# A change to a kernel

A Trainium2 kernel in Tile. Each change is traced through the code before it is run; then its result is given, and at the end why.

## The inputs

From the reference program:

~~~python
D_MODEL = 1024
BATCH = 1
SEQ = 512
DEPTH = 1
PLE_DIM = 256
MIX_WIDTH = D_MODEL
ATTN_WIDTH = MIX_WIDTH // 2
SGU_WIDTH = MIX_WIDTH - ATTN_WIDTH
HEAD_DIM = 64
N_ATTN_HEADS = ATTN_WIDTH // HEAD_DIM
N_SGU_GROUPS = 4
SGU_GROUP_DIM = SGU_WIDTH // N_SGU_GROUPS
SGU_CHUNK = 128
DILATION_PAIRS = ((128, 1), (512, 4), (2048, 16))
QBLK = 128
D_FF = ((8 * D_MODEL + 3 * 256 - 1) // (3 * 256)) * 256
PROJ_COLS = 3 * ATTN_WIDTH + 2 * SGU_WIDTH
EPS = 1e-6
NEG = -1e30
DEPTH_2 = 2
N_MIXERS = 2
N_A_LAYERS = (DEPTH_2 + 1) // 2
N_B_LAYERS = DEPTH_2 // 2
Q_BLOCK = 128
SB_HEADS = 16
SB_HEAD_DIM = D_MODEL // SB_HEADS
DSA_HEADS = 16
DSA_LATENT = 128
DSA_V_DIM = D_MODEL // DSA_HEADS
IDX_HEADS = 8
IDX_DIM = 64
TOPK_MAX = 256
DSA_IN = DSA_HEADS * DSA_LATENT + DSA_LATENT + IDX_HEADS * IDX_DIM + IDX_DIM + IDX_HEADS
NUM_BUCKETS = 32
MAX_DISTANCE = 128
FFN_DIM = 2816
CONV_W = 3
RMS_EPS = 1e-6
NEG_2 = -1e30
_drawn_inputs = setup_inputs
def setup_inputs(seed=0):
    out = dict(first_inputs(seed))
    for name, value in second_inputs(seed + 1).items():
        if name != "x":
            out[name + "_2"] = value
    return out
def setup_inputs(seed=0):
    import zlib
    import numpy as np
    out = dict(_drawn_inputs(seed))
    spreads = {}
    factors = {'sgu_ln_g': 3.478,
     'sgu_ln_b': 6.822,
     'b_pe_gate': 8.0,
     'ada_b_2': 6.372,
     'norm_mix_2': 6.356,
     'norm_ffn_2': 4.896,
     'dsa_q_norm_2': 8.0,
     'dsa_k_norm_2': 8.0,
     'rel_bias_2': 5.067,
     'ffn_conv_b_2': 8.0}
    for name, (base, spread) in spreads.items():
        noise = np.random.default_rng([zlib.crc32(name.encode()), seed]).standard_normal(out[name].shape)
        drawn = base * np.exp(spread * noise) if base else spread * noise
        out[name] = __import__('jax').numpy.asarray(drawn.astype(out[name].dtype))
    for name, factor in factors.items():
        out[name] = (out[name] * factor).astype(out[name].dtype)
    return out
~~~

## The kernel

This version passes the check below. Parts that the changes do not touch are left out, as marked.

~~~python
import math
from contextlib import ExitStack
import concourse.bass as bass
import concourse.tile as tile
from concourse import mybir
F32 = mybir.dt.float32
F32R = mybir.dt.float32r
BF16 = mybir.dt.bfloat16
AF = mybir.ActivationFunctionType
ALU = mybir.AluOpType
PSUM = bass.MemoryType.PSUM
P = 128
S = 512
NB = S // P
D = 1024
KD = D // P
# ... lines 17 to 19 left out
NEG = -1e30
SENT = -3.0e38
TOPK = 128
AH, SBH, DH, IH = 8, 16, 16, 8
# ... lines 24 to 37 left out
def t5_buckets():
    out = []
    for n in range(S):
        if n < 16:
            out.append(n)
        else:
            v = 16 + int(math.log(n / 16) / math.log(128 / 16) * 16)
            out.append(min(v, 31))
    return out
class K:
    def __init__(self, tc, a, stop=99):
# ... lines 49 to 57 stand in the diff
        raw = self.t(self.wp, [P, UNIT], F32, "raw", bufs=4)
        nc.sync.dma_start(raw[:, :n], src[:, :n])
        out, c = [], 0
        for w in widths:
            hi = self.t(self.wp, [P, 512], F32R, "whi", bufs=7)
            lo = self.t(self.wp, [P, 512], F32R, "wlo", bufs=7)
            nc.scalar.copy(hi[:, :w], raw[:, c:c + w])
            (eng or nc.vector).tensor_sub(lo[:, :w], raw[:, c:c + w], hi[:, :w].bitcast(F32))
            out.append((hi, lo))
# ... lines 67 to 73 stand in the diff
    def units(self, srcs):
        nc = self.nc
        raws, out = [], [[] for _ in srcs]
        for src in srcs:
            raws.append(self.t(self.wp, [P, UNIT], F32, "raw", bufs=4))
            nc.sync.dma_start(raws[-1], src)
        for j in range(2):
            for raw, o in zip(raws, out):
                hi = self.t(self.wp, [P, 512], F32R, "whi", bufs=7)
                lo = self.t(self.wp, [P, 512], F32R, "wlo", bufs=7)
                part = raw[:, j * 512:(j + 1) * 512]
                nc.scalar.copy(hi, part)
                nc.vector.tensor_sub(lo, part, hi.bitcast(F32))
# ... lines 87 to 100 stand in the diff
            if k % 2 == 0:
                w = self.unit(srcs[k // 2])
            hi, lo = w[k % 2]
# ... lines 104 to 109 stand in the diff
        self.turn = (self.turn + 1) % 5
        return self.bank("sc" if self.turn > 2 else "mm")
    def mm_ps(self):
        return self.bank("mm")
    def sc_ps(self):
        return self.bank("sc")
    def tr_ps(self):
        return self.t(self.pp, [P, 2, S], F32, "tt", bufs=1)[:, 0, :]
    def four(self):
        return [self.bank("mm"), self.bank("mm"), self.bank("mm"), self.bank("po")]
    def add_square(self, acc, src, pool=None, tag="acc", eng=None):
        if acc is None:
            return self.square(src, self.t(pool or self.sp, [P, S], F32, tag, bufs=1))
        (eng or self.nc.gpsimd).tensor_add(acc, acc, self.square(src))
        return acc
    def square(self, src, out=None):
        sq = self.t(self.sp, [P, S], F32, "sq", bufs=2) if out is None else out
        self.nc.scalar.activation(sq, src, AF.Square)
        return sq
    def rsqrt(self, x, tag="rc", bufs=3, scale=1.0, pool=None):
# ... lines 130 to 141 left out
        if scale != 1.0:
            nc.vector.tensor_scalar(z, z, scale, None, op0=ALU.mult)
        return z
    def stats(self, src, ones, out=None):
        rc = self.norm_cols(src, ones)
        return rc, self.norm_rows(rc, out)
    def norm_cols(self, src, ones):
# ... lines 149 to 155 stand in the diff
        nc.gpsimd.tensor_tensor(rc, ms, self.mhalf[:, :NB], op=ALU.pow)
        return rc
    def norm_rows(self, rc, out=None):
# ... lines 159 to 165 stand in the diff
        if out == "bc":
            R = self.t(self.cp, [P, D], F32, "bc", bufs=1)[:, :S]
        else:
            R = self.t(self.sp, [P, S], F32, "R", bufs=1) if out is None else out
        nc.vector.tensor_copy(R, pb)
        return R
    def split(self, src, i, kind="h", pool=None):
        pool = pool or self.xp
        hi = self.t(pool, [P, S], F32R, f"{kind}h{i}", bufs=1)
        lo = self.t(pool, [P, S], F32R, f"{kind}l{i}", bufs=1)
        self.nc.scalar.copy(hi, src)
        self.nc.vector.tensor_sub(lo, src, hi.bitcast(F32))
        return hi, lo
    def split_scaled(self, src, col, i, kind="h", pool=None):
        pool = pool or self.xp
        tags = (f"hl{2 * i}", f"hl{2 * i + 1}") if kind == "hl" else (f"{kind}h{i}", f"{kind}l{i}")
        hi, lo = (self.t(pool, [P, S], F32R, tag, bufs=1) for tag in tags)
        self.nc.scalar.activation(hi, src, AF.Copy, scale=col)
        self.nc.vector.scalar_tensor_tensor(lo, src, col, hi.bitcast(F32), op0=ALU.mult, op1=ALU.subtract)
        return hi, lo
    def col(self, name, i=0):
        c = COLS[name] + i
        return self.consts[:, c:c + 1]
    def build(self):
        tc, nc, a = self.tc, self.nc, self.a
        with ExitStack() as ctx:
            cp = ctx.enter_context(tc.tile_pool(name="const", bufs=1))
            self.wp = ctx.enter_context(tc.tile_pool(name="w", bufs=1))
            self.xp = ctx.enter_context(tc.tile_pool(name="x", bufs=1))
            self.sp = ctx.enter_context(tc.tile_pool(name="small", bufs=1))
            self.dp = ctx.enter_context(tc.tile_pool(name="dram", bufs=1, space=bass.MemoryType.DRAM))
            self.pp = ctx.enter_context(tc.tile_pool(name="banks", bufs=1, space=PSUM))
            self.cp = cp
            X = [self.t(self.xp, [P, S], F32, f"X{k}") for k in range(KD)]
# ... lines 200 to 225 left out
            X, M, R = self.mixer_a(X)
# ... lines 227 to 247 left out
    def mixer_a(self, X):
        tc, nc, a = self.tc, self.nc, self.a
        xs = []
        def take(k):
            if k:
                nc.sync.dma_start(X[k], a["x"][:, k])
            xs.append(self.split_scaled(X[k], self.col("ln_pre_mix", k), k))
            return xs[k]
        with ExitStack() as ctx:
            mp = ctx.enter_context(tc.tile_pool(name="mixa", bufs=1))
            gctx = ctx.enter_context(ExitStack())
            pm2 = gctx.enter_context(tc.tile_pool(name="gate", bufs=1))
# ... lines 260 to 279 left out
            onesr = self.t(pm2, [1, P], F32, "onesr")
            nc.vector.memset(onesr, 1.0)
            lnb = self.t(pm2, [P, P], F32, "lnb")
            nc.scalar.dma_start(lnb, a["sgu_ln_b"].to_broadcast([P, P]))
            zt, mv = [], self.t(pm2, [P, 16, 2], F32, "mv")
            for tb in range(NB):
                z = self.t(pm2, [P, 512], F32, f"z{tb}")
                nc.scalar.activation(z, pz[tb], AF.Gelu_apprx_tanh, scale=rc0[:, tb:tb + 1])
                for g in range(4):
                    st = self.t(pm2, [P, 6], F32, "bnst", bufs=4)
                    nc.vector.bn_stats(st, z[:, g * P:(g + 1) * P])
                    nc.vector.bn_aggr(mv[:, tb * 4 + g, :], st)
                zt.append(z)
            lnr = self.t(pm2, [P, 16], F32, "lnr")
            nc.vector.tensor_scalar(lnr, mv[:, :, 1], EPS, None, op0=ALU.add)
            lnr2 = self.rsqrt(lnr, "lnr2", 1, pool=pm2)
# ... lines 296 to 303 stand in the diff
                for g in range(4):
                    gs, c = slice(g * P, (g + 1) * P), tb * 4 + g
                    nc.vector.tensor_scalar(zt[tb][:, gs], zt[tb][:, gs], mv[:, c, 0:1], lnr2[:, c:c + 1],
                                            op0=ALU.subtract, op1=ALU.mult)
            sacc, ms = None, [None] * 8
            for g in range(4):
                pu = self.mm_ps()
                self.slabs([pu], [self.unit(w0[4 + g])], xs)
                u = self.t(pm2, [P, S], F32, "u", bufs=2)
                nc.vector.tensor_mul(u, pu, R0)
# ... lines 314 to 320 stand in the diff
                                               pmx.rearrange("p (b i) -> p b i", b=NB), self.col("sgu_ln_g"),
                                               RB[:, g:g + 1, :].to_broadcast([P, NB, P]), op0=ALU.mult, op1=ALU.add)
                nc.vector.tensor_mul(u, u, m)
                ms[4 + g] = self.split_scaled(u, self.col("sgu_out_norm", g), 4 + g, "m", mp)
                sacc = self.add_square(sacc, u, mp, "sacc")
            dist, base = self.dilated_bias(pm2, mp)
            gctx.close()
            at = ctx.enter_context(tc.tile_pool(name="atta", bufs=1))
            qs = [self.t(at, [P, 2, S], F32R, f"qs{b}") for b in range(2)]
            self.rel_bias(at)
# ... lines 331 to 388 stand in the diff
                macc = self.add_square(macc, M[n], eng=nc.vector if n == 7 else None)
                if n:
                    nc.scalar.mul(M[n - 1], M[n - 1], self.col("ln_post_mix", n - 1))
# ... lines 392 to 419 stand in the diff
            f = self.t(self.sp, [P, S], F32, "sq", bufs=2)
            nc.vector.scalar_tensor_tensor(f, src, scale, R, op0=ALU.mult, op1=ALU.mult)
            src, scale = f, 1.0
        for h in range(2):
            hs, other = slice(h * 64, h * 64 + 64), slice(64 - h * 64, 128 - h * 64)
            nc.scalar.activation(out[hs, h, :], src[hs], AF.Copy, scale=scale)
            nc.vector.scalar_tensor_tensor(out[other, h, :], src[hs], scale, out[hs, h, :].bitcast(F32),
                                           op0=ALU.mult, op1=ALU.subtract)
    def stack_k(self, pool, src, R=None):
# ... lines 429 to 434 left out
        for h in range(2):
            hs, other = slice(h * 64, h * 64 + 64), slice(64 - h * 64, 128 - h * 64)
            nc.scalar.copy(k[hs, h, 0, :], src[hs])
            nc.vector.tensor_sub(k[hs, h, 1, :], src[hs], k[hs, h, 0, :].bitcast(F32))
            nc.sync.dma_start(k[other, h].bitcast(F32), k[hs, h].bitcast(F32))
        return k
# ... lines 441 to 447 stand in the diff
    def dilated_bias(self, pool, keep):
        nc = self.nc
        dist = self.t(keep, [P, S], F32, "dist")
        nc.gpsimd.iota(dist, pattern=[[-1, S]], base=S - P, channel_multiplier=1, allow_small_or_imprecise_dtypes=True)
        cnt = self.t(pool, [P, S], F32, "cnt")
        nc.vector.memset(cnt, 0.0)
        nc.vector.tensor_scalar(cnt, dist, 128.0, None, op0=ALU.is_le)
# ... lines 455 to 462 left out
        base = self.t(keep, [P, S], F32, "lbase")
        t2 = self.t(pool, [P, S], F32, "lt2")
        nc.vector.tensor_scalar(base, cnt, 0.0, 1e30, op0=ALU.is_equal, op1=ALU.mult)
# ... lines 466 to 468 left out
        nc.gpsimd.affine_select(base, base, pattern=[[-1, S]], compare_op=ALU.is_ge, fill=1e30,
                                base=S - P, channel_multiplier=1)
        return dist, base
    def softmax(self, pool, sb, nm, L, sign):
        nc = self.nc
        e = self.t(pool, [P, L], F32, f"A{L}", bufs=4)
        den = self.t(pool, [P, 1], F32, "den", bufs=3)
        nc.scalar.activation(e, sb[:, :L], AF.Exp, bias=nm, scale=sign, accum_out=den)
        rd = self.t(pool, [P, 1], F32, "rd", bufs=2)
        nc.vector.reciprocal(rd, den)
        nc.vector.tensor_scalar(e, e, rd, None, op0=ALU.mult)
# ... lines 480 to 497 stand in the diff
        with tc.tile_pool(name="ffn", bufs=1) as fp:
            ps = self.four()
            w = self.units([a["w_gate_up"][i] for i in range(4)])
            for k in range(KD):
                self.post(X, M, R, k)
                xs.append(self.split_scaled(X[k], self.col("ln_pre_ffn", k), k))
            self.slabs(ps, w, xs)
            for k in range(KD):
                acc = self.add_square(acc, X[k])
            _, R = self.stats(acc, self.ones1k)
# ... lines 508 to 574 left out
        ps = self.any_ps()
# ... lines 576 to 583 left out
        for _ in range(n):
            next(self.ada, None)
    def dots(self, jobs):
        nc, raw = self.nc, None
        for i, (src, row, out) in enumerate(jobs):
# ... lines 589 to 592 left out
    def ada_steps(self, l):
        nc, a = self.nc, self.a
        cb = self.broadcast_row(bass.AP(tensor=self.c_row.tensor, offset=self.c_row.offset, ap=[[0, P], [1, D]]))
        mod = self.mod[l]
        yield from self.dots([(a["ada_w"][l, f], cb, mod[:, f:f + 1]) for f in range(48)])
        c = COLS[f"ada_b{l}"]
        nc.vector.tensor_add(mod, mod, self.consts[:, c:c + 48])
        for j, norm in enumerate(("norm_mix", "norm_ffn")):
            c = COLS[f"{norm}{l}"]
# ... lines 602 to 608 stand in the diff
        nc.sync.dma_start(flat, rows)
        for j in range(2):
            b = 2 * l + j
            sh = self.broadcast_row(bass.AP(tensor=flat.tensor, offset=flat.offset + 24 * j * P, ap=[[0, P], [1, D]]))
            yield from self.dots([(a["w_first"][b, i], sh, self.bsh[b][:, i:i + 1]) for i in range(4)])
# ... lines 614 to 625 left out
    def enter(self, X, b, ws):
        nc = self.nc
        pss = [self.bank("mm"), self.bank("mm"), self.bank("sc"), self.bank("po")]
        w = self.units(ws)
        self.slabs(pss, w, self.xd, ks=range(0, 2))
        rc = self.norm_cols(self.acc, self.ones1k)
        self.slabs(pss, w, self.xd, ks=range(2, 4))
        R = self.norm_rows(rc)
        self.slabs(pss, w, self.xd, ks=range(4, KD))
# ... lines 635 to 641 left out
        mod, sh = self.mod[b // 2], 24 * (b % 2)
        def operand(pool, tag):
            xs = []
            for k in range(KD):
                hi = self.t(self.xp, [P, S], F32R, f"hh{k}", bufs=1)
                lo = self.t(self.xp, [P, S], F32R, f"hl{k}", bufs=1)
# ... lines 648 to 650 left out
                nc.scalar.copy(hi, f)
                nc.vector.tensor_sub(lo, f, hi.bitcast(F32))
                xs.append((hi, lo))
            return xs
        return slab, operand
    def project(self, X, src, ms, l, gate, b):
        state = {}
# ... lines 658 to 676 stand in the diff
            w = a["sb_w_in"]
            slab, operand = self.enter(X, 0, [w[8 + i] for i in range(4)])
            identb = self.t(mp, [P, P], BF16, "identb")
            nc.vector.tensor_copy(identb, self.ident)
            dmask = self.t(mp, [P, S], F32, "keep", bufs=2)[:, :P]
            nc.vector.memset(dmask, 0.0)
            nc.gpsimd.affine_select(dmask, dmask, pattern=[[-1, P]], compare_op=ALU.is_gt, fill=NEG, base=0, channel_multiplier=1)
            dmaskb = self.t(mp, [P, P], BF16, "dmaskb")
            nc.vector.tensor_copy(dmaskb, dmask)
            zero = self.t(mp, [P, 1], F32, "zero")
            nc.vector.memset(zero, 0.0)
            V = [self.t(mp, [P, 1024], F32, f"v{tb}") for tb in range(NB)]
            qs, ks = [self.t(mp, [P, 2, S], F32R, f"qs{b}") for b in range(2)], {}
            def take(i, j, src):
                if j == 0:
                    self.stack_q(qs[i % 2], src, 0.125)
                else:
                    ks[i] = self.stack_k(mp, src)
            xs = operand(mp, lambda k: f"mh{k}" if k < 6 else f"ml{k - 6}")
# ... lines 696 to 744 stand in the diff
    def ffn_conv(self, X, l):
        tc, nc, a = self.tc, self.nc, self.a
        with tc.tile_pool(name="ffn", bufs=1) as fp:
            w = a["ffn_w_up"][l]
# ... lines 749 to 751 left out
            xs = operand(fp, lambda k: f"Hh{14 + k}")
# ... lines 753 to 778 left out
    def mixer_dsa(self, X):
        tc, nc, a = self.tc, self.nc, self.a
        with ExitStack() as ctx:
            Tw = self.Tw
            mp = ctx.enter_context(tc.tile_pool(name="dsa", bufs=1))
# ... lines 784 to 804 left out
            for h in range(2):
                hs = slice(h * 64, h * 64 + 64)
                nc.scalar.copy(ki[hs, 0, 0, :], pk[0:64])
                if h == 0:
                    nc.vector.tensor_sub(ki[hs, 0, 1, :], pk[0:64], ki[hs, 0, 0, :].bitcast(F32))
                else:
                    nc.scalar.copy(ki[hs, 0, 1, :], ki[0:64, 0, 1, :].bitcast(F32))
            wiT = self.t(mp, [P, S], F32, "Th", bufs=2)[:IH]
# ... lines 813 to 819 stand in the diff
            for qb in range(1, NB):
                L = (qb + 1) * P
                isc = self.t(mp, [P, L], F32, f"isc{qb}")
                for h in range(IH):
                    ps = self.sc_ps()
                    self.stacked(ps, qi[h // 2], ki, h % 2, qb)
# ... lines 826 to 832 left out
                nc.gpsimd.affine_select(isc[:, L - P:L], isc[:, L - P:L], pattern=[[-1, P]], compare_op=ALU.is_ge,
                                        fill=NEG, base=0, channel_multiplier=1)
                work[qb] = isc
            def rounds(n):
                for _ in range(n):
                    for qb in range(1, NB):
                        L = (qb + 1) * P
                        m8 = self.t(mp, [P, 8], F32, "m8", bufs=8)
                        nc.vector.max(m8, work[qb][:, :L])
                        nc.vector.match_replace(work[qb][:, :L], m8, work[qb][:, :L], SENT)
            ones32 = self.t(mp, [P, 32], F32, "ones32")
            nc.vector.memset(ones32, 1.0 / DH / 8)
# ... lines 845 to 875 stand in the diff
            nc.vector.tensor_mul(gg, self.col("dsa_q_norm"), self.col("dsa_k_norm"))
            kn = self.t(mp, [P, S], F32, "kn")
            nc.vector.scalar_tensor_tensor(kn, lat, gg, Rk, op0=ALU.mult, op1=ALU.mult)
            lh = self.t(mp, [P, S], F32R, "q14")
            ll = self.t(mp, [P, S], F32R, "q15")
            nc.scalar.copy(lh, lat)
            nc.vector.tensor_sub(ll, lat, lh.bitcast(F32))
            wu = self.unit(a["dsa_w_uv"])
            V = [self.t(mp, [P, 1024], F32, f"v{tb}") for tb in range(NB)]
            for half in range(2):
                for tb in range(NB):
                    ts = slice(tb * P, (tb + 1) * P)
                    ps = self.mm_ps()
# ... lines 889 to 896 stand in the diff
                if qb == 0:
                    pk_ = self.t(mp, [P, L], F32, "pick0")
                    nc.vector.memset(pk_, 0.0)
                else:
                    pk_ = work[qb]
                    nc.vector.tensor_scalar(pk_[:, :L], work[qb][:, :L], SENT, NEG, op0=ALU.not_equal, op1=ALU.mult)
                nc.gpsimd.affine_select(pk_[:, L - P:L], pk_[:, L - P:L], pattern=[[-1, P]], compare_op=ALU.is_ge,
# ... lines 904 to 940 stand in the diff
        rb = self.t(self.cp, [DH, 32], F32, "rb")
        nc.gpsimd.dma_start(rb, a["rel_bias"])
        row = self.t(pool, [P, 2, S], F32, "AT", bufs=2).rearrange("p a b -> p (a b)")[:DH]
        b = t5_buckets()
# ... lines 945 to 953 left out
        self.Tw = self.dp.tile([DH, 1024], F32, name="Tw", tag="Tw")
# ... lines 955 to 988 left out
    last = w[:, 2688:2760].reshape(KD, P, 72).transpose(1, 0, 2).reshape(1, P, 576)
    last = np.concatenate([last, np.zeros((1, P, 448), np.float32)], 2)
# ... lines 991 to 998 left out
    sb, ds, up = i["sb_w_in_2"][0], i["dsa_w_in_2"][0], i["ffn_w_up_2"]
# ... lines 1000 to 1007 left out
    parts = {
        "norm_mix0": i["norm_mix_2"][0], "norm_mix1": i["norm_mix_2"][1],
        "norm_ffn0": i["norm_ffn_2"][0], "norm_ffn1": i["norm_ffn_2"][1],
        "dsa_q_norm": i["dsa_q_norm_2"], "dsa_k_norm": i["dsa_k_norm_2"],
        "ada_b0": i["ada_b_2"][0], "ada_b1": i["ada_b_2"][1],
    }
# ... lines 1014 to 1016 left out
def kernel(_stop=99, **inputs):
# ... lines 1018 to 1021 left out
    arrays, args = {}, {}
    for name, v in lay_out(inputs).items():
        arrays[f"in_{name}"] = v
        args[name] = nc.dram_tensor(f"in_{name}", v.shape, mybir.dt.from_np(v.dtype), kind="ExternalInput").ap()
# ... lines 1026 to 1031 left out
~~~

## The check

Each version is built for the chip and then run in the instruction-level simulator with its race detector on. The run must end, and the outputs must be finite and agree with the reference within bounds. A version can fail by a data race, a semaphore race, a deadlock, NaN or inf, wrong values, a read of memory that it has not written, or a refusal by the build. The simulator fills memory that was never written with NaN and refuses most reads of bytes that still belong to an earlier tile. Tile gives a tile its slot at its first write; tiles of one tag take their slots in the order in which the code first writes them, while other ready work may be reordered; a deadlock over slots is found when the kernel is built.

## Change 1, to the kernel above

~~~diff
--- before.py
+++ after.py
@@ -49,9 +49,23 @@
         self.tc, self.nc, self.a, self.stop = tc, tc.nc, a, stop
         self.n = 0
         self.turn = 0
+        self.last = None
     def t(self, pool, shape, dt=F32, tag="t", bufs=None):
         self.n += 1
         return pool.tile(list(shape), dt, name=f"{tag}_{self.n}", tag=tag, bufs=bufs)
+    def order(self, on):
+        self.last = [] if on else None
+    def queue(self, ins):
+        if self.last is not None:
+            for before in self.last:
+                self.tc.add_manual_dep(ins.ins, before.ins.name,
+                                       mybir.DependencyInfo(mybir.DependencyClass.NoSync, mybir.DependencyReason.DATA),
+                                       reason="issue order")
+            self.last = [ins]
+    def matmul(self, *args, **kw):
+        self.queue(self.nc.tensor.matmul(*args, **kw))
+    def transpose(self, *args):
+        self.queue(self.nc.tensor.transpose(*args))
     def unit(self, src, widths=(512, 512), eng=None):
         nc = self.nc
         n = sum(widths)
@@ -67,7 +81,7 @@
             c += w
         return out
     def mm3(self, out, wh, wl, xh, xl, start, stop):
-        mm = self.nc.tensor.matmul
+        mm = self.matmul
         mm(out, wl, xh, start=start, stop=False)
         mm(out, wh, xh, start=False, stop=False)
         mm(out, wh, xl, start=False, stop=stop)
@@ -87,14 +101,24 @@
                 o.append((hi, lo))
         return out
     def slabs(self, pss, parts, xs, m=P, per=4, ks=None, n=None):
+        for _ in self.slab_steps(pss, parts, xs, m, per, ks, n):
+            pass
+    def slab_steps(self, pss, parts, xs, m=P, per=4, ks=None, n=None):
         n = n or len(xs)
+        pause = False
         for k in range(n) if ks is None else ks:
             xh, xl = xs[k]
             s = slice(k % per * m, k % per * m + m)
             for ps, w in zip(pss, parts):
+                if pause:
+                    yield
+                pause = True
                 hi, lo = w[k // per]
                 self.mm3(ps, hi[:, s], lo[:, s], xh, xl, k == 0, k == n - 1)
     def tokmajor(self, pss, srcs, xs):
+        for _ in self.tok_steps(pss, srcs, xs):
+            pass
+    def tok_steps(self, pss, srcs, xs):
         w = []
         for k in range(KD):
             xh, xl = xs(k) if callable(xs) else xs[k]
@@ -104,6 +128,8 @@
             for tb in range(NB):
                 ts = slice(tb * P, (tb + 1) * P)
                 self.mm3(pss[tb], xh[:, ts], xl[:, ts], hi, lo, k == 0, k == KD - 1)
+                if (k, tb) != (KD - 1, NB - 1):
+                    yield
     def bank(self, tag):
         return self.t(self.pp, [P, S], F32, tag, bufs=BANKS[tag])
     def any_ps(self):
@@ -149,7 +175,7 @@
         nc = self.nc
         pc = self.tr_ps()
         for tb in range(NB):
-            nc.tensor.matmul(pc[:, tb:tb + 1], src[:, tb * P:(tb + 1) * P], ones[:, 0:1], start=True, stop=True)
+            self.matmul(pc[:, tb:tb + 1], src[:, tb * P:(tb + 1) * P], ones[:, 0:1], start=True, stop=True)
         ms = self.t(self.sp, [P, NB], F32, "ms", bufs=2)
         nc.vector.tensor_scalar(ms, pc[:, :NB], EPS, None, op0=ALU.add)
         rc = self.t(self.sp, [P, NB], F32, "rc", bufs=3)
@@ -159,7 +185,7 @@
         nc = self.nc
         pb = self.tr_ps()
         for tb in range(NB):
-            nc.tensor.matmul(pb[:, tb * P:(tb + 1) * P], rc[:, tb:tb + 1].to_broadcast([P, P]),
+            self.matmul(pb[:, tb * P:(tb + 1) * P], rc[:, tb:tb + 1].to_broadcast([P, P]),
                              self.ident, start=True, stop=True)
         if out == "psum":
             return pb
@@ -296,8 +322,8 @@
             pr = self.sc_ps()
             for g in range(4):
                 gs = slice(g * P, (g + 1) * P)
-                nc.tensor.matmul(pr[:, gs], lnb, wmT[:, g, :], start=True, stop=False)
-                nc.tensor.matmul(pr[:, gs], onesr, bsr[:, gs], start=False, stop=True)
+                self.matmul(pr[:, gs], lnb, wmT[:, g, :], start=True, stop=False)
+                self.matmul(pr[:, gs], onesr, bsr[:, gs], start=False, stop=True)
             RB = self.t(pm2, [P, 4, P], F32, "RB")
             nc.scalar.copy(RB, pr.rearrange("p (g i) -> p g i", g=4))
             for tb in range(NB):
@@ -314,7 +340,7 @@
                 nc.scalar.activation(u, u, AF.Gelu_apprx_tanh)
                 pmx = self.sc_ps()
                 for tb in range(NB):
-                    nc.tensor.matmul(pmx[:, tb * P:(tb + 1) * P], zt[tb][:, g * P:(g + 1) * P], wmT[:, g, :],
+                    self.matmul(pmx[:, tb * P:(tb + 1) * P], zt[tb][:, g * P:(g + 1) * P], wmT[:, g, :],
                                      start=True, stop=True)
                 m = self.t(pm2, [P, S], F32, "m", bufs=2)
                 nc.vector.scalar_tensor_tensor(m.rearrange("p (b i) -> p b i", b=NB),
@@ -331,58 +357,71 @@
             aacc, ks = [None], {}
             def project(i, j):
                 ps = self.mm_ps()
-                self.slabs([ps], [self.unit(w0[12 + 2 * i + j])], xs)
+                yield from self.slab_steps([ps], [self.unit(w0[12 + 2 * i + j])], xs)
                 if j == 0:
                     self.stack_q(qs[i % 2], ps, -0.125, R0)
                 else:
                     ks[i] = self.stack_k(at, ps, R0)
-            def weights(h):
-                A = []
-                Bt = self.t(at, [P, S], F32, "Bt", bufs=1)
-                nc.vector.scalar_tensor_tensor(Bt, dist, 2.0 ** (-8.0 * (h + 1.0) / AH), base, op0=ALU.mult, op1=ALU.add)
-                for qb in range(NB):
-                    L = (qb + 1) * P
-                    ps = self.sc_ps()
-                    self.stacked(ps, qs[h // 2 % 2], ks[h // 2], h % 2, qb)
-                    sb = self.t(at, [P, S], F32, "sb", bufs=2)
-                    nm = self.t(at, [P, 1], F32, "nm", bufs=3)
-                    nc.vector.tensor_tensor_reduce(sb[:, :L], ps[:, :L], Bt[:, S - L:], scale=1.0,
-                                                   scalar=3.0e38, op0=ALU.add, op1=ALU.min, accum_out=nm)
-                    A.append(self.softmax(at, sb, nm, L, -1.0))
-                return A
-            def apply(i, A):
-                o = self.av(at, A, lambda kb, h: V[kb][:, (2 * i + h) * 64:(2 * i + h + 1) * 64], nc.scalar.copy)
-                if i < 2:
-                    ms[i] = self.split_scaled(o, self.col("attn_out_norm", i), i, "m", mp)
+            bias = {}
+            def block(h, qb):
+                if qb == 0:
+                    bias[h] = self.t(at, [P, S], F32, "Bt", bufs=1)
+                    nc.vector.scalar_tensor_tensor(bias[h], dist, 2.0 ** (-8.0 * (h + 1.0) / AH), base, op0=ALU.mult, op1=ALU.add)
+                L = (qb + 1) * P
+                ps = self.sc_ps()
+                self.stacked(ps, qs[h // 2 % 2], ks[h // 2], h % 2, qb)
+                sb = self.t(at, [P, S], F32, "sb", bufs=2)
+                nm = self.t(at, [P, 1], F32, "nm", bufs=3)
+                nc.vector.tensor_tensor_reduce(sb[:, :L], ps[:, :L], bias[h][:, S - L:], scale=1.0,
+                                               scalar=3.0e38, op0=ALU.add, op1=ALU.min, accum_out=nm)
+                return self.softmax(at, sb, nm, L, -1.0)
+            def av(i, A):
+                o, tr, mul = self.av(at, A, lambda kb, h: V[kb][:, (2 * i + h) * 64:(2 * i + h + 1) * 64], nc.scalar.copy)
+                def end():
+                    if i < 2:
+                        ms[i] = self.split_scaled(o, self.col("attn_out_norm", i), i, "m", mp)
+                    else:
+                        ms[i] = self.split_scaled(o, self.col("attn_out_norm", i), i, "hl")
+                    aacc[0] = self.add_square(aacc[0], o)
+                return tr, mul, end
+            M, macc = [], None
+            def filler():
+                for j in (1, 0):
+                    yield from project(1, j)
+                    yield
+                rc = self.norm_cols(sacc, self.ones512)
+                for i in (2, 3):
+                    for j in (1, 0):
+                        yield from project(i, j)
+                        if i == 2 and j == 1:
+                            Rs = self.norm_rows(rc, self.t(mp, [P, S], F32, "sacc", bufs=1))
+                        yield
+                for n in range(8):
+                    ps = self.mm_ps()
+                    yield from self.slab_steps([ps], [self.unit(a["w_out"][n][:, 512:], (512,))], ms[4:])
+                    m = self.t(self.xp, [P, S], F32, f"hh{n}", bufs=1)
+                    nc.vector.tensor_mul(m, ps, Rs)
+                    M.append(m)
+                    yield
+            for j in (1, 0):
+                for _ in project(0, j):
+                    pass
+            self.attend(AH // 2, block, av, filler(), (18, 16, 14, 12, 12), 8)
+            aacc = aacc[0]
+            pss = []
+            for n in range(3):
+                pss.append(self.mm_ps())
+                self.slabs(pss[-1:], [self.unit(a["w_out"][n][:, :512], (512,))], ms[:4])
+                if n == 0:
+                    rc = self.norm_cols(aacc, self.ones512)
+                if n == 1:
+                    Ra = self.norm_rows(rc, self.t(mp, [P, S], F32, "sacc", bufs=1))
+            for n in range(8):
+                if n < 3:
+                    ps = pss[n]
                 else:
-                    ms[i] = self.split_scaled(o, self.col("attn_out_norm", i), i, "hl")
-                aacc[0] = self.add_square(aacc[0], o)
-            todo = [(i, j) for i in range(4) for j in range(2)]
-            for _ in range(4):
-                project(*todo.pop(0))
-            M, macc, Rs = [], None, [None]
-            def gate_part(n):
-                ps = self.mm_ps()
-                self.slabs([ps], [self.unit(a["w_out"][n][:, 512:], (512,))], ms[4:])
-                m = self.t(self.xp, [P, S], F32, f"hh{n}", bufs=1)
-                nc.vector.tensor_mul(m, ps, Rs[0])
-                M.append(m)
-            def fill(h):
-                if h < 4:
-                    project(*todo.pop(0))
-                if h == 3:
-                    Rs[0] = self.t(mp, [P, S], F32, "sacc", bufs=1)
-                    self.stats(sacc, self.ones512, out=Rs[0])
-                if h > 3:
-                    gate_part(2 * h - 8)
-                    gate_part(2 * h - 7)
-            self.attend(AH // 2, weights, apply, fill, False)
-            aacc = aacc[0]
-            Ra = self.t(mp, [P, S], F32, "sacc", bufs=1)
-            self.stats(aacc, self.ones512, out=Ra)
-            for n in range(8):
-                ps = self.mm_ps()
-                self.slabs([ps], [self.unit(a["w_out"][n][:, :512], (512,))], ms[:4])
+                    ps = self.mm_ps()
+                    self.slabs([ps], [self.unit(a["w_out"][n][:, :512], (512,))], ms[:4])
                 m = self.t(at, [P, S], F32, "sb", bufs=2)
                 nc.vector.tensor_mul(m, ps, Ra)
                 nc.vector.tensor_add(M[n], M[n], m)
@@ -392,28 +431,31 @@
             nc.scalar.mul(M[7], M[7], self.col("ln_post_mix", 7))
         _, R = self.stats(macc, self.ones1k, out="bc")
         return X, M, R
-    def attend(self, pairs, weights, apply, fill, spread=False):
-        A = [weights(0), weights(1)]
-        for i in range(pairs):
-            nxt = []
-            for h in range(2):
-                if spread:
-                    fill(2 * i + h)
+    def attend(self, pairs, block, av, filler, budget, ahead=0):
+        A = None
+        self.order(True)
+        for _ in range(ahead):
+            next(filler, None)
+        for i in range(-1, pairs):
+            nxt, n = [[], []], budget[i + 1]
+            if i >= 0:
+                tr, mul, end = av(i, A)
+            for s in range(8):
                 if i + 1 < pairs:
-                    nxt.append(weights(2 * i + 2 + h))
-            apply(i, A)
+                    nxt[s // NB].append(block(2 * i + 2 + s // NB, s % NB))
+                if i >= 0 and s % 2:
+                    tr(s // 2)
+                    if s > 1:
+                        mul(s // 2 - 1)
+                for _ in range((s + 1) * n // 8 - s * n // 8):
+                    next(filler, None)
+            if i >= 0:
+                mul(NB - 1)
+                end()
             A = nxt
-            for h in range(2):
-                if not spread:
-                    fill(2 * i + h)
-    def padded(self, pool):
-        out = []
-        for b in range(2):
-            q = self.t(pool, [P, 2, S], F32, f"qz{b}")
-            self.nc.gpsimd.memset(q[64:, 0, :], 0.0)
-            self.nc.gpsimd.memset(q[:64, 1, :], 0.0)
-            out.append(q)
-        return out
+        for _ in filler:
+            pass
+        self.order(False)
     def stack_q(self, out, src, scale, R=None):
         nc = self.nc
         if R is not None:
@@ -441,7 +483,7 @@
     def stacked(self, ps, q, k, h, qb, stop=True):
         n = max((qb + 1) * P, 256)
         for j in (1, 0):
-            self.nc.tensor.matmul(ps[:, :n], q[:, h, qb * P:(qb + 1) * P], k[:, h % k.shape[1], j, :n], start=j == 1, stop=stop and j == 0)
+            self.matmul(ps[:, :n], q[:, h, qb * P:(qb + 1) * P], k[:, h % k.shape[1], j, :n], start=j == 1, stop=stop and j == 0)
     def post(self, X, M, R, k):
         self.nc.vector.tensor_mul(M[k], M[k], R)
         self.nc.vector.tensor_add(X[k], X[k], M[k])
@@ -480,18 +522,23 @@
         return e
     def av(self, pool, A, V, copy):
         nc = self.nc
-        out = self.bank("po")
-        for kb in range(NB):
+        out, at = self.bank("po"), {}
+        def tr(kb):
             n = S - kb * P
             pt = self.t(self.pp, [P, 2, S], F32, "tt", bufs=1)
             for h in range(2):
                 for qb in range(kb, NB):
-                    nc.tensor.transpose(pt[:, h, (qb - kb) * P:(qb - kb + 1) * P], A[h][qb][:, kb * P:(kb + 1) * P], self.ident)
-            at = self.t(pool, [P, 2, S], F32, "AT", bufs=2)
-            copy(at[:, :, :n], pt[:, :, :n])
+                    self.transpose(pt[:, h, (qb - kb) * P:(qb - kb + 1) * P], A[h][qb][:, kb * P:(kb + 1) * P], self.ident)
+            at[kb] = self.t(pool, [P, 2, S], F32, "AT", bufs=2)
+            if copy is None:
+                nc.vector.tensor_copy(at[kb][:, 0, :n], pt[:, 0, :n])
+                nc.scalar.copy(at[kb][:, 1, :n], pt[:, 1, :n])
+            else:
+                copy(at[kb][:, :, :n], pt[:, :, :n])
+        def mul(kb):
             for h in range(2):
-                nc.tensor.matmul(out[h * 64:h * 64 + 64, kb * P:], V(kb, h), at[:, h, :n], start=kb == 0, stop=kb == NB - 1)
-        return out
+                self.matmul(out[h * 64:h * 64 + 64, kb * P:], V(kb, h), at[kb][:, h, :S - kb * P], start=kb == 0, stop=kb == NB - 1)
+        return out, tr, mul
     def ffn_a(self, X, M, R):
         tc, nc, a = self.tc, self.nc, self.a
         acc, xs = None, []
@@ -602,7 +649,7 @@
             nc.vector.scalar_tensor_tensor(self.A[2 * l + j], mod[:, 24 * j + 8:24 * j + 16], 1.0, self.consts[:, c:c + KD],
                                            op0=ALU.add, op1=ALU.mult)
         pt = self.tr_ps()
-        nc.tensor.transpose(pt[:48, :P], mod, self.ident)
+        self.transpose(pt[:48, :P], mod, self.ident)
         rows = self.t(self.sp, [P, S], F32, "sq", bufs=2)[:48, :P]
         nc.scalar.copy(rows, pt[:48, :P])
         flat = self.dp.tile([48, P], F32, name=f"mods{l}", tag=f"mods{l}")
@@ -658,19 +705,26 @@
         def start(k):
             if not state:
                 state.update(ps=[self.mm_ps() for _ in range(3)], w=self.units([src[i] for i in range(3)]), k=0)
-            self.slabs(state["ps"], state["w"], ms, ks=range(state["k"], k), n=KD)
+            for j in range(state["k"], k):
+                yield from self.slab_steps(state["ps"], state["w"], ms, ks=[j], n=KD)
+                yield
             state["k"] = k
+        def fourth(k):
+            state["ps"].append(self.sc_ps())
+            state["w"].append(self.unit(src[3]))
+            yield from self.slab_steps(state["ps"][3:], state["w"][3:], ms, ks=range(k), n=KD)
+            yield
         def rest():
             self.begin()
-            start(KD)
-            ps = state["ps"]
+            ps, w = state["ps"], state["w"]
+            self.slabs(ps, w, ms, ks=range(state["k"], KD))
             for n in range(KD):
-                if n > 2:
+                if not ps:
                     ps = [self.mm_ps()]
                     self.slabs(ps, [self.unit(src[n])], ms)
                 self.residual(X, n, ps.pop(0), l, gate, b)
                 self.step()
-        return start, rest
+        return start, fourth, rest
     def mixer_sb(self, X):
         tc, nc, a = self.tc, self.nc, self.a
         with tc.tile_pool(name="sb", bufs=1) as mp:
@@ -696,49 +750,51 @@
             for i in range(2):
                 for j in range(2):
                     take(i, j, slab(2 * i + j))
-            def values(half):
-                pv = [self.mm_ps(), self.mm_ps(), self.mm_ps(), self.sc_ps()]
-                self.tokmajor(pv, [w[4 * half + i] for i in range(4)], xs)
+            def values(half, pv):
+                yield from self.tok_steps(pv, [w[4 * half + i] for i in range(4)], xs)
                 for tb in range(NB):
                     nc.scalar.copy(V[tb][:, half * 512:(half + 1) * 512], pv[tb])
             ms = []
-            def weights(h):
-                A = []
-                for qb in range(NB):
-                    L = (qb + 1) * P
-                    ps = self.sc_ps()
-                    self.stacked(ps, qs[h // 2 % 2], ks[h // 2], h % 2, qb, False)
-                    nc.tensor.matmul(ps[:, L - P:L], identb, dmaskb, start=False, stop=True)
-                    keep = self.t(mp, [P, S], F32, "keep", bufs=2)
-                    nc.scalar.activation(keep[:, :L], ps[:, :L], AF.Sigmoid, scale=-1.0)
-                    beta = self.t(mp, [P, L], F32, f"A{L}", bufs=4)
-                    nc.scalar.activation(beta, ps[:, :L], AF.Sigmoid)
-                    left = keep
-                    nc.vector.tensor_tensor_scan(left[:, :L][:, ::-1], keep[:, :L][:, ::-1], zero.to_broadcast([P, L]), 1.0,
-                                                 op0=ALU.mult, op1=ALU.add)
-                    nc.gpsimd.tensor_mul(beta[:, :L - 1], beta[:, :L - 1], left[:, 1:L])
-                    A.append(beta)
-                return A
-            def apply(i, A):
-                o = self.av(mp, A, lambda kb, h: V[kb][:, (2 * i + h) * 64:(2 * i + h + 1) * 64], nc.vector.tensor_copy)
-                if i < 6:
-                    ms.append(self.split(o, i, "m", mp))
-                    return
-                m = self.t(mp, [P, 2, 2, S], F32R, "k", bufs=2)
-                nc.scalar.copy(m[:, 0, 0, :], o)
-                nc.vector.tensor_sub(m[:, 0, 1, :], o, m[:, 0, 0, :].bitcast(F32))
-                ms.append((m[:, 0, 0, :], m[:, 0, 1, :]))
-            def fill(h):
-                if h < 12:
-                    i, j = h // 2 + 2, h % 2
-                    pq = self.mm_ps()
-                    self.slabs([pq], [self.unit(w[8 + 2 * i + j])], xs)
-                    take(i, j, pq)
-                if h == 5:
-                    values(1)
-            values(0)
-            start, rest = self.project(X, a["sb_w_out"], ms, 0, 2, 1)
-            self.attend(SBH // 2, weights, apply, fill, True)
+            def block(h, qb):
+                L = (qb + 1) * P
+                ps = self.sc_ps()
+                self.stacked(ps, qs[h // 2 % 2], ks[h // 2], h % 2, qb, False)
+                self.matmul(ps[:, L - P:L], identb, dmaskb, start=False, stop=True)
+                keep = self.t(mp, [P, S], F32, "keep", bufs=2)
+                nc.scalar.activation(keep[:, :L], ps[:, :L], AF.Sigmoid, scale=-1.0)
+                beta = self.t(mp, [P, L], F32, f"A{L}", bufs=4)
+                nc.scalar.activation(beta, ps[:, :L], AF.Sigmoid)
+                nc.vector.tensor_tensor_scan(keep[:, :L][:, ::-1], keep[:, :L][:, ::-1], zero.to_broadcast([P, L]), 1.0,
+                                             op0=ALU.mult, op1=ALU.add)
+                nc.gpsimd.tensor_mul(beta[:, :L - 1], beta[:, :L - 1], keep[:, 1:L])
+                return beta
+            def av(i, A):
+                o, tr, mul = self.av(mp, A, lambda kb, h: V[kb][:, (2 * i + h) * 64:(2 * i + h + 1) * 64], None if i == 7 else nc.vector.tensor_copy)
+                def end():
+                    if i < 6:
+                        ms.append(self.split(o, i, "m", mp))
+                        return
+                    m = self.t(mp, [P, 2, 2, S], F32R, "k", bufs=2)
+                    nc.scalar.copy(m[:, 0, 0, :], o)
+                    nc.vector.tensor_sub(m[:, 0, 1, :], o, m[:, 0, 0, :].bitcast(F32))
+                    ms.append((m[:, 0, 0, :], m[:, 0, 1, :]))
+                return tr, mul, end
+            def filler():
+                tt = self.t(self.pp, [P, 2, S], F32, "tt", bufs=1)
+                yield from values(1, [tt[:, 0, :], tt[:, 1, :], self.bank("po"), self.mm_ps()])
+                yield
+                for i in range(2, 8):
+                    for j in (1, 0):
+                        pq = self.mm_ps()
+                        yield from self.slab_steps([pq], [self.unit(w[8 + 2 * i + j])], xs)
+                        take(i, j, pq)
+                        yield
+                yield from start(KD - 1)
+                yield from fourth(KD - 1)
+            for _ in values(0, [self.mm_ps(), self.mm_ps(), self.mm_ps(), self.sc_ps()]):
+                pass
+            start, fourth, rest = self.project(X, a["sb_w_out"], ms, 0, 2, 1)
+            self.attend(SBH // 2, block, av, filler(), (38, 16, 16, 16, 16, 16, 10, 12, 16))
             self.step(100)
             self.ada = self.ada_steps(1)
             rest()
@@ -813,7 +869,7 @@
             nc.scalar.mul(wiT, pk[64:72], IH ** -0.5)
             pw = self.tr_ps()
             for qb in range(NB):
-                nc.tensor.transpose(pw[:, qb * IH:(qb + 1) * IH], wiT[:, qb * P:(qb + 1) * P], self.ident[:IH, :IH])
+                self.transpose(pw[:, qb * IH:(qb + 1) * IH], wiT[:, qb * P:(qb + 1) * P], self.ident[:IH, :IH])
             wi = self.t(mp, [P, NB, IH], F32, "wi")
             nc.vector.tensor_copy(wi, pw[:, :NB * IH].rearrange("p (b h) -> p b h", b=NB))
             work = [None] * NB
@@ -845,31 +901,33 @@
             Q, rq = [], []
             def query(h, n):
                 pq = self.mm_ps()
-                self.slabs([pq], [self.unit(w[6 + h], eng=nc.gpsimd)], xs)
+                yield from self.slab_steps([pq], [self.unit(w[6 + h], eng=nc.gpsimd)], xs)
                 q = self.t(mp, [P, S], F32, f"q{h}")
                 nc.scalar.copy(q, pq)
                 Q.append(q)
                 rounds(n)
             def norms(h):
-                pn = self.bank("po")
-                sq = []
+                pn = self.mm_ps()
                 for j in range(4):
-                    sq.append(self.t(mp, [P, S], F32, "A512", bufs=4))
-                    nc.scalar.activation(sq[j], Q[h - 3 + j], AF.Square)
-                for j in range(4):
-                    nc.tensor.matmul(pn[j * 32:(j + 1) * 32, :], ones32, sq[j], start=True, stop=True)
+                    sq = self.square(Q[h - 3 + j])
+                    yield
+                    self.matmul(pn[j * 32:(j + 1) * 32, :], ones32, sq, start=True, stop=True)
                 rows = self.t(mp, [P, S], F32, "bm", bufs=2)
                 nc.scalar.copy(rows, pn)
-                pt = self.tr_ps()
+                yield
+                yield
+                pt = self.mm_ps()
                 for qb in range(NB):
-                    nc.tensor.transpose(pt[:, qb * P:(qb + 1) * P], rows[:, qb * P:(qb + 1) * P], self.ident)
+                    self.transpose(pt[:, qb * P:(qb + 1) * P], rows[:, qb * P:(qb + 1) * P], self.ident)
                 ms_ = self.t(mp, [P, NB, 4], F32, "qms", bufs=2)
                 nc.vector.tensor_scalar(ms_, pt.rearrange("p (b j r) -> p b j r", b=NB, j=4)[:, :, :, 0], EPS, None, op0=ALU.add)
                 r_ = self.rsqrt(ms_.rearrange("p b j -> p (b j)"), f"rq{h // 4}", 1, 128.0 ** -0.5, mp)
                 rq.append(r_.rearrange("p (b j) -> p b j", b=NB))
             for h in range(4):
-                query(h, 2)
-            norms(3)
+                for _ in query(h, 2):
+                    pass
+            for _ in norms(3):
+                pass
             Rk = self.t(mp, [P, S], F32, "bm", bufs=2)
             self.stats(self.square(lat), self.ones128, out=Rk)
             gg = self.t(mp, [P, 1], F32, "gg")
@@ -889,8 +947,10 @@
                     self.mm3(ps, lh[:, ts], ll[:, ts], wu[half][0], wu[half][1], True, True)
                     nc.scalar.copy(V[tb][:, half * 512:(half + 1) * 512], ps)
             for h in range(4, 8):
-                query(h, 2)
-            norms(7)
+                for _ in query(h, 2):
+                    pass
+            for _ in norms(7):
+                pass
             pick = [None] * NB
             for qb in range(NB):
                 L = (qb + 1) * P
@@ -904,37 +964,46 @@
                                         fill=NEG, base=0, channel_multiplier=1)
                 pick[qb] = pk_
             ms = []
-            def weights(h):
-                Th = self.t(mp, [P, S], F32, "Th", bufs=2)
-                nc.sync.dma_start(Th, bass.AP(tensor=Tw.tensor, offset=Tw.offset + h * 1024, ap=[[1, P], [1, S]]))
-                A = []
-                for qb in range(NB):
-                    L = (qb + 1) * P
-                    ps = self.sc_ps()
-                    nc.tensor.matmul(ps[:, :L], Q[h][:, qb * P:(qb + 1) * P], kn[:, :L], start=True, stop=True)
-                    bm = self.t(mp, [P, S], F32, "bm", bufs=2)
-                    nc.gpsimd.tensor_add(bm[:, :L], Th[:, :L][:, ::-1], pick[qb][:, :L])
-                    sb = self.t(mp, [P, S], F32, "sb", bufs=2)
-                    nc.vector.scalar_tensor_tensor(sb[:, :L], ps[:, :L], rq[h // 4][:, qb, h % 4:h % 4 + 1], bm[:, :L],
-                                                   op0=ALU.mult, op1=ALU.add)
-                    nm = self.t(mp, [P, 1], F32, "nm", bufs=4)
-                    nc.vector.tensor_reduce(nm, sb[:, :L], axis=mybir.AxisListType.X, op=ALU.max, negate=True)
-                    A.append(self.softmax(mp, sb, nm, L, 1.0))
-                return A
-            def apply(i, A):
-                o = self.av(mp, A, lambda kb, h: V[kb][:, (2 * i + h) * 64:(2 * i + h + 1) * 64], nc.scalar.copy)
-                hi = self.t(mp, [P, S], F32R, f"q{2 * i}")
-                lo = self.t(mp, [P, S], F32R, f"q{2 * i + 1}")
-                nc.scalar.copy(hi, o)
-                nc.vector.tensor_sub(lo, o, hi.bitcast(F32))
-                ms.append((hi, lo))
-            def fill(h):
-                if h < 8:
-                    query(8 + h, 0)
-                if h in (4, 8):
-                    norms(h + 7)
-            start, rest = self.project(X, a["dsa_w_out"], ms, 1, 2, 3)
-            self.attend(DH // 2, weights, apply, fill)
+            Ts = {}
+            def block(h, qb):
+                if qb == 0:
+                    Ts[h] = self.t(mp, [P, S], F32, "Th", bufs=2)
+                    nc.sync.dma_start(Ts[h], bass.AP(tensor=Tw.tensor, offset=Tw.offset + h * 1024, ap=[[1, P], [1, S]]))
+                L = (qb + 1) * P
+                ps = self.sc_ps()
+                self.matmul(ps[:, :L], Q[h][:, qb * P:(qb + 1) * P], kn[:, :L], start=True, stop=True)
+                bm = self.t(mp, [P, S], F32, "bm", bufs=2)
+                nc.gpsimd.tensor_add(bm[:, :L], Ts[h][:, :L][:, ::-1], pick[qb][:, :L])
+                sb = self.t(mp, [P, S], F32, "sb", bufs=2)
+                nc.vector.scalar_tensor_tensor(sb[:, :L], ps[:, :L], rq[h // 4][:, qb, h % 4:h % 4 + 1], bm[:, :L],
+                                               op0=ALU.mult, op1=ALU.add)
+                nm = self.t(mp, [P, 1], F32, "nm", bufs=4)
+                nc.vector.tensor_reduce(nm, sb[:, :L], axis=mybir.AxisListType.X, op=ALU.max, negate=True)
+                return self.softmax(mp, sb, nm, L, 1.0)
+            def av(i, A):
+                o, tr, mul = self.av(mp, A, lambda kb, h: V[kb][:, (2 * i + h) * 64:(2 * i + h + 1) * 64], nc.scalar.copy)
+                def end():
+                    hi = self.t(mp, [P, S], F32R, f"q{2 * i}")
+                    lo = self.t(mp, [P, S], F32R, f"q{2 * i + 1}")
+                    nc.scalar.copy(hi, o)
+                    nc.vector.tensor_sub(lo, o, hi.bitcast(F32))
+                    ms.append((hi, lo))
+                return tr, mul, end
+            def filler():
+                norm = iter(())
+                for h in range(8, 16):
+                    for _ in query(h, 0):
+                        yield
+                        next(norm, None)
+                    yield
+                    if h in (11, 15):
+                        norm = norms(h)
+                for _ in start(KD - 1):
+                    yield
+                    next(norm, None)
+                yield from fourth(KD - 1)
+            start, fourth, rest = self.project(X, a["dsa_w_out"], ms, 1, 2, 3)
+            self.attend(DH // 2, block, av, filler(), (14, 12, 12, 10, 12, 12, 5, 5, 12))
             rest()
     def rel_bias(self, pool):
         nc, a = self.nc, self.a
~~~

### Trace

1. Hunks in order.
 - `order`/`queue`/`matmul`/`transpose`: while ordering is on, a NoSync edge from each PE instruction to the one before it.
 - `mm3`, `norm_cols`, `norm_rows`, gate matmuls, `stacked`, `ada_steps`: routed through the wrappers.
 - `slabs`/`tokmajor`: become generators `slab_steps`/`tok_steps`; the old names drain them.
 - `mixer_a`: `block`, `av`, `filler`. Tags `Bt`, `k`, `sacc`, `hh{n}`, `sb`; banks `mm`, `sc`, `po`, `tt`.
 - `attend`: software-pipelined with a budget per pair; `padded` removed.
 - `K.av`: split into `tr(kb)` and `mul(kb)`. Tags `tt` (1), `AT` (2), `po`.
 - `project`: `start` becomes a generator, `fourth` takes an `sc` bank, `rest` finishes k=7.
 - `mixer_sb`: `values(1)` runs in the filler on `tt`, `po`, `mm`.
 - `mixer_dsa`: `query` and `norms` become generators. `norms` moves from `po` and `tt` to `mm`, and its squares from `A512` to `sq`.

2. Ordering wrapper. `self.last = None` is set in `__init__`, so calls outside `attend` add nothing. `order(True)` sets `[]`; the first instruction gets no edge, and each later one gets an edge to its predecessor through `add_manual_dep`. Inside `attend`, PE order is therefore code order. Any slot wait on PE now blocks every later PE instruction, which is the fact to carry into each filler.

3. `K.av`. Calls fall at s=1: tr(0); s=3: tr(1), mul(0); s=5: tr(2), mul(1); s=7: tr(3), mul(2); then mul(3). `AT` has two slots: tr(2) needs at[0], already read by mul(0). `tt` is freed by the copy of the previous tr. `po` is first written in mul(0), after the previous pair's `end()` was emitted. The two heads write partitions 0-63 and 64-127, which are different quadrants; the Trainium skill's PSUM page says groups in different quadrants of one bank are independent. This closes.

4. `mixer_a` filler. One project is 7 inner yields plus one, so 8 nexts. `ahead=8` finishes (1,1). Counting from there: (1,0) ends at 8, (2,1) at 16, (2,0) at 24, (3,1) at 32, (3,0) at 40, then eight 4-next `w_out` units to 72. The budget sums to 18+16+14+12+12 = 72.
 ks[2] is created at next 16, at s=7 of i=-1 (cumulative 15 after s=6, 18 after s=7), behind block(1,3). qs[0] is rewritten at 24 in i=0 and read in i=1.

5. Does ks[3] block? It is made at next 32, in s=6 of i=0 (18+14). If `k` has two slots there too, it needs ks[1], whose last reader block(3,3) is emitted at s=7. The waiting instruction is a copy in `stack_k`, not a PE instruction; block(3,3)'s matmuls do not read ks[3], and their `sc` bank is freed by earlier `tensor_tensor_reduce` work. The release can happen and the copy follows. M[0] on `hh0` comes at next 44, after the last `xs` read at 40. No fault.

6. `mixer_sb`. `values(1)` is 31+1 = 32 nexts, inside the first 38, so `tt` and `po` are free again before av of i=0. Pairs 2 to 7 take 16 nexts each, up to 128, exactly the cumulative budget after i=5 (38+16·5+10). Pair 7's blocks run in i=6.
 `start(7)` takes 21 nexts (129-149) and `fourth(7)` takes 7 (150-156); the budget total is 156. In i=6 it consumes j=0..3, and in i=7 j=4..6, with ms[6] appended at the end of i=6. The three `mm` banks have no other user then, and `fourth` takes `sc` in i=7, when no block runs.
 Weights: 6 `whi` tiles plus 2 against 7 slots; the eighth reuses a half-0 tile whose last reader was k=3. Closed. `begin` and the code around `any_ps` at their calls are left out and not judged.

7. `mixer_dsa` availability. Eight queries take 64 nexts. `norms` has 6 yields, so 7 nexts complete it. norms(11) runs during query 12 and ends in next 40; head 8 is first read in i=3, after 48. norms(15) runs inside `for _ in start(KD - 1)`, on nexts 66 to 72; head 12 is read in i=5, after a cumulative 72. The `rq` list therefore has its fourth entry just in time; no index error.

8. Which banks are live during nexts 65-72? `mm` capacity first: `BANKS` is left out, but the code fixes it. Eight banks exist, `tt` takes two (`[P, 2, S]`, bufs=1). `any_ps` rotates three `mm` to two `sc`, `four` uses three `mm` plus `po`, and `values(0)` uses three `mm` plus `sc`. With `po` at one, 3+2+1+2 = 8. So `mm` has three slots.

9. Trips by hand:
 - Next 65: `norm = norms(h)`; `start` makes three `mm_ps()` tiles ps0, ps1, ps2 and writes ps0 (j=0); yields.
 - Next 66: norm #1 creates `pn = self.mm_ps()` and the first square; then `start` writes ps1. Two `mm` slots held.
 - Next 67: norm #2 issues `self.matmul(pn[j * 32:(j + 1) * 32, :], ...)` for j=0, pn's first write: third slot. Then `start` issues the first `mm3` into ps2: a fourth live `mm` tile.
 - Next 68: norm #3 issues pn j=1; j=2 and j=3 follow at nexts 69 and 70, and `nc.scalar.copy(rows, pn)` at 70.

10. Who can free a slot for ps2? ps0 and ps1 are still accumulating: their k=7 matmul and `residual` are in `rest()`, after `attend`. pn is freed only after its copy, which needs its matmuls j=1..3. Those matmuls are chained by `queue` behind ps2's first matmul. So ps2 waits for pn's release, pn's release waits for pn j=1, and pn j=1 waits for ps2 on the PE chain. The cycle is closed.

11. Could reordering rescue it? The NoSync chain forbids pn j=1..3 from passing ps2. First writes of one tag keep code order (ps0, ps1, pn, ps2), so ps2 cannot take pn's slot first either. Earlier queries' banks are already released after their scalar copy, which adds no slot beyond three. norms(11) shares with a query that holds only one bank, so it never meets this.

12. Remaining places: `Th`, `bm` and `pick` keep their producers before the reads. `fourth` takes `sc` in i=7, with no block running. The filler total of 92 nexts fits the budget of 94.

13. Weighing: data order, rotation of `k`, `qs`, `AT` and weight tiles hold. The one fault is certain on every schedule: four `mm` tiles live over three banks at next 67 of the dsa filler, under a fixed PE order. It should appear as a slot deadlock when the kernel is built. The only doubt is the left-out `BANKS`; four `mm` banks would remove the cycle.

Verdict before the run: it deadlocks (chance of passing: 8 in 100).

### Result

The version deadlocked.

~~~text
DeadlockException: Deadlock detected!
Tile raw_3448_14016 (needed by I-14017, InstDMACopy from kernel.py::73) is waiting for a slot of tag 'raw' of pool 'w' (bufs=4); all of that tag's slots are held by raw_3395_13778, raw_3421_13887, raw_3430_13930, raw_3439_13973.
Tile Th_3287_13491 (needed by I-13492, InstDMACopy from kernel.py::971) is waiting for a slot of tag 'Th' of pool 'dsa' (bufs=2); all of that tag's slots are held by Th_3209_13272, Th_3254_13405.
Tile whi_3398_13784 (needed by I-13786, InstTensorCopy from kernel.py::78) is waiting for a slot of tag 'whi' of pool 'w' (bufs=7); all of that tag's slots are held by whi_3195_13239, whi_3197_13243, whi_3199_13247, whi_3201_13251, whi_3203_13255, whi_3205_13259, whi_3396_13780.
Tile mm_3191_13232 (needed by I-13291, InstMatmult from kernel.py::66) is waiting for a slot of tag 'mm' of pool 'banks' (bufs=3); all of that tag's slots are held by mm_3189_13230, mm_3190_13231, mm_3207_13266.
Tile sq_3228_13324 (needed by I-13325, InstActivation from kernel.py::153) is waiting for a slot of tag 'sq' of pool 'small' (bufs=2); all of that tag's slots are held by sq_3217_13289, sq_3227_13318.
If the tiles on a line above must be live at the same time, raise bufs= for their tag or give some of them another tag.
  line 1096, in kernel: with tile.TileContext(nc) as tc:
~~~

## Trying a fix

Steps 9 and 10 found it: `mm_3189` and `mm_3190` are ps0 and ps1, `mm_3207` is `pn`, and `mm_3191` (I-13291) is ps2. The repair tried here finishes `norms(15)` before `start` takes its three banks, yet before head 12 reads `rq`.

~~~diff
--- before.py
+++ after.py
@@ -999,7 +999,6 @@
                     if h in (11, 15):
                         norm = norms(h)
-                for _ in start(KD - 1):
-                    yield
-                    next(norm, None)
+                yield from norm
+                yield from start(KD - 1)
                 yield from fourth(KD - 1)
             start, fourth, rest = self.project(X, a["dsa_w_out"], ms, 1, 2, 3)
~~~

`norms(15)` ends at next 71, inside the 72 before head 12 is read; it holds at most `pn` and `pt`, and only then does `start` take three `mm` banks. `start` runs through next 91; `fourth` runs from 92 to 98, past the budget of 94, and the final drain in `attend` completes it. Later nexts only make `ms` safer. The blocks' `bm` slots have no PE reader; that of `rows` frees after its transposes. The left-out lines and a fault in `rest` remain the risk. Chance of passing: 83 in 100.

The patched version passed the check.

The run confirms that the check finds no slot deadlock once `norms(15)` ends before `start`; the patched version was not run on a chip. The patch cures the fault. It gives up the interleaving of `norms(15)` with `start`, and leaves steps of `fourth` to the drain after the last pair. Raising the last budget entry from 12 to 16 would cover all 98 nexts; no run tested that.

## Why change 1 failed

A slot is released only after the last read or write of its tile, and inside `attend` the NoSync chain fixes PE order. Where every holder of the tag's slots has a reader that depends on a PE instruction behind the waiter, none of them can therefore ever release its slot. The rule comes from the printed code and the message. Before the change, `norms` used `po` and `tt`, and `start` ran only inside `rest`, so the two never competed for `mm`.

On a chip. The build stops while the instructions are being ordered, so no program exists and nothing reaches a chip.

On a chip. The build stops while the instructions are being ordered, so no program exists and nothing reaches a chip.

The trace in hindsight. Steps 9 and 10 decided it, and the message names the same holders and the same waiter. Step 8 inferred three `mm` banks from `any_ps`, `four` and `values(0)`, with `BANKS` left out; `bufs=3` in the message confirms it. Step 5 assumed two `k` slots for the left-out part of `stack_k`, and step 6 set `begin` aside; the deadlock alone did not test them. The patched version keeps the rest of the change and passes the check, so no second fault was hidden there.

To carry over. When a helper that takes a bank is interleaved with an accumulation that holds several banks of the same tag, and PE order is chained, count the live tiles of that tag at each resume and check that, when a tile has to wait, some holder can be released without any PE instruction that stands behind the waiter in the chain.
